# A change to a kernel

A Trainium2 kernel in raw Bass. Each change is traced through the code before it is run; then its result is given, and at the end why.

## The inputs

From the reference program:

~~~python
D_MODEL = 1024
BATCH = 1
SEQ = 512
DEPTH = 1
HEAD_DIM = 64
ROPE_THETA = 10000.0
EPS = 1e-6
NEG_INF = -1e30
DSW_WINDOWS = (128, 512, 2048)
DSW_DILATIONS = (1, 4, 16)
DSW_GROUPS = 3
DSW_HEADS_PER_GROUP = D_MODEL // 128
DSW_HEADS = DSW_GROUPS * DSW_HEADS_PER_GROUP
DSW_QKV_WIDTH = DSW_HEADS * HEAD_DIM
DSW_OUT_WIDTH = DSW_HEADS_PER_GROUP * HEAD_DIM
DIFF_HEADS = D_MODEL // (2 * HEAD_DIM)
DIFF_QK_WIDTH = DIFF_HEADS * 2 * HEAD_DIM
DIFF_V_WIDTH = DIFF_HEADS * 2 * HEAD_DIM
Q_BLOCK = 128
IN_WIDTHS = (DSW_QKV_WIDTH, DSW_QKV_WIDTH, DSW_QKV_WIDTH, DSW_OUT_WIDTH,
             DIFF_QK_WIDTH, DIFF_QK_WIDTH, DIFF_V_WIDTH, DIFF_V_WIDTH,
             2 * D_MODEL)
IN_WIDTH = sum(IN_WIDTHS)
kernel_name = "hybrid_dilated_diff_attention_block"
_drawn_inputs = setup_inputs
def setup_inputs(seed: int = 0) -> dict:
    key = jax.random.key(seed)
    ks = jax.random.split(key, 20)
    D = D_MODEL
    nrm = jax.random.normal
    x = nrm(ks[0], (BATCH, SEQ, D), jnp.float32)
    c = nrm(ks[1], (BATCH, D), jnp.float32)
    positions = (jnp.arange(SEQ, dtype=jnp.int32)[None, :]
                 + jax.random.randint(ks[2], (BATCH, 1), 0, 1024, dtype=jnp.int32))
    w_ada = nrm(ks[3], (DEPTH, D, 3 * D), jnp.float32) * (0.5 * D ** -0.5)
    b_ada = nrm(ks[4], (DEPTH, 3 * D), jnp.float32) * 0.02
    norm_pre = 1.0 + 0.01 * nrm(ks[5], (DEPTH, D), jnp.float32)
    w_in = nrm(ks[6], (DEPTH, D, IN_WIDTH), jnp.float32) * D ** -0.5
    lambda_q1 = nrm(ks[7], (DEPTH, HEAD_DIM), jnp.float32) * 0.1
    lambda_k1 = nrm(ks[8], (DEPTH, HEAD_DIM), jnp.float32) * 0.1
    lambda_q2 = nrm(ks[9], (DEPTH, HEAD_DIM), jnp.float32) * 0.1
    lambda_k2 = nrm(ks[10], (DEPTH, HEAD_DIM), jnp.float32) * 0.1
    diff_subln = 1.0 + 0.01 * nrm(ks[11], (DEPTH, 2 * HEAD_DIM), jnp.float32)
    w_proj_a = nrm(ks[12], (DEPTH, DSW_OUT_WIDTH, D), jnp.float32) * DSW_OUT_WIDTH ** -0.5
    w_proj_b = nrm(ks[13], (DEPTH, DIFF_V_WIDTH, D), jnp.float32) * DIFF_V_WIDTH ** -0.5
    w_out = nrm(ks[14], (DEPTH, D, D), jnp.float32) * D ** -0.5
    norm_post = 1.0 + 0.01 * nrm(ks[15], (DEPTH, D), jnp.float32)
    return {"x": x, "c": c, "positions": positions, "w_ada": w_ada, "b_ada": b_ada,
            "norm_pre": norm_pre, "w_in": w_in, "lambda_q1": lambda_q1, "lambda_k1": lambda_k1,
            "lambda_q2": lambda_q2, "lambda_k2": lambda_k2, "diff_subln": diff_subln,
            "w_proj_a": w_proj_a, "w_proj_b": w_proj_b, "w_out": w_out, "norm_post": norm_post}
def setup_inputs(seed=0):
    import zlib
    import numpy as np
    out = dict(_drawn_inputs(seed))
    spreads = {}
    factors = {'norm_pre': 8.0,
     'lambda_q1': 63.904,
     'lambda_k1': 64.0,
     'lambda_q2': 32.01,
     'lambda_k2': 49.104,
     'diff_subln': 64.0,
     'norm_post': 47.441}
    for name, (base, spread) in spreads.items():
        noise = np.random.default_rng([zlib.crc32(name.encode()), seed]).standard_normal(out[name].shape)
        drawn = base * np.exp(spread * noise) if base else spread * noise
        out[name] = __import__('jax').numpy.asarray(drawn.astype(out[name].dtype))
    for name, factor in factors.items():
        out[name] = (out[name] * factor).astype(out[name].dtype)
    return out
~~~

## The kernel

This version passes the check below. Parts that the changes do not touch are left out, as marked.

~~~python
from contextlib import ExitStack
import numpy as np
import concourse.bass as bass
from concourse import mybir
from concourse.alu_op_type import AluOpType as ALU
ACT = mybir.ActivationFunctionType
F32 = mybir.dt.float32
F32R = mybir.dt.float32r
BF16 = mybir.dt.bfloat16
I32 = mybir.dt.int32
AX_X = mybir.AxisListType.X
P = 128
D = 1024
S = 512
KT = D // P
NT = S // P
HD = 64
BW = 256
EPS = 1e-6
SCALE = HD ** -0.5
NEG = -1e30
LAMBDA_INIT = 0.8 - 0.6
# ... lines 23 to 30 left out
N_WIN, N_DIFF = 6, 4
# ... lines 32 to 36 left out
        self.kind, self.which, self.weights, self.col, self.nk = kind, which, weights, col, nk
# ... lines 38 to 40 left out
        self.kind, self.which = block.kind, block.which
        self.ticks = 1 if block.kind in ("v", "a") else 2
        self.first, self.last = first_tick, first_tick + self.ticks - 1
class Step:
    def __init__(self, s, stage, head, part, hd, tick, late, last):
        self.s, self.stage, self.head, self.part, self.hd, self.last = s, stage, head, part, hd, last
        self.group = group_of(stage)
# ... lines 48 to 54 stand in the diff
        c = n * BW
        stage_block.append(len(blocks))
# ... lines 57 to 66 left out
    for pair in range(2):
# ... lines 68 to 85 left out
        t.last = 7
    t0 = [start_tick[b] for b in stage_block]
    steps, hd = [], 0
    for n in range(STAGES):
        g = group_of(n)
        heads, parts = (2, 4) if g == 3 else (4, 2 if g == 0 else 1)
        pace = {0: 1.25, 1: 2.5, 2: 2.5, 3: 2}[g] if n else 1
        begin = t0[n + 1] + (0 if n else 2) + (g in (1, 2))
        order = [(h, p) for h in range(heads) for p in range(parts)] if g else \
            [(h, p) for pair in (0, 2) for p in range(parts) for h in (pair, pair + 1)]
        for i, (h, p) in enumerate(order):
            first = i - i % 2
            tick, late = begin + int(i * pace), 0
            if g < 3:
                tick = begin + int(first * pace)
                late = i % 2 if g == 0 else int(i * pace) - int(first * pace)
# ... lines 102 to 107 left out
def build(nc, x, c, positions, w_ada, b_ada, norm_pre, w_in, lambda_q1, lambda_k1, lambda_q2,
          lambda_k2, diff_subln, w_proj_a, w_proj_b, w_out, norm_post, rope_rows, out):
    blocks, tiles, start_tick, END, T0, steps = plan()
    NB = len(blocks)
    def by_tick(items, at):
        found = {}
        for i in items:
            found.setdefault(at(i), []).append(i)
        return lambda t: found.get(t, [])
    tiles_done = by_tick(tiles, lambda t: t.last)
    scores_at = by_tick(steps, lambda s: s.scores)
    trans_at = by_tick(steps, lambda s: s.trans)
# ... lines 120 to 131 stand in the diff
    vt_at = by_tick([t for t in tiles if t.kind == "vt"], lambda t: free_turn(t.last + (1 if t.j else 2)))
    N_CH = 4
# ... lines 134 to 162 left out
    turned_no = {}
# ... lines 164 to 192 left out
        if t.kind in "ab":
# ... lines 194 to 197 left out
    Z_DONE = {2 * t.which + t.j: z_no[t.u] + 1 for t in tiles if t.kind == "zd"}
# ... lines 199 to 202 left out
    for stage in range(N_WIN):
# ... lines 204 to 206 left out
    COPIED_BEFORE, n = {}, 0
    for s in steps:
        COPIED_BEFORE[s.s] = n
# ... lines 210 to 212 left out
        if t.kind in "qk":
            mults_of[t.which] = rope_no[t.u]
    v_of = {t.which: v_no[t.u] for t in tiles if t.kind == "v"}
# ... lines 216 to 221 stand in the diff
            return on.enter_context(nc.sbuf_tensor(name, shape, dt))
        def sem(name):
            return ctx.enter_context(nc.semaphore(name))
        proj = ctx.enter_context(nc.psum_tensor("proj", [P, 4, S], F32))
        score = ctx.enter_context(nc.psum_tensor("score", [P, 2, S], F32))
        turned = ctx.enter_context(nc.psum_tensor("turned", [P, S], F32))
        sums = ctx.enter_context(nc.psum_tensor("sums", [P, S], F32))
        def spare(name):
            scope = ExitStack()
# ... lines 231 to 238 left out
        zd = sb("zd", [P, 8, S])
        scope = ExitStack()
        block2_hi = sb("block2_hi", [P, KT, BW], F32R, scope)
# ... lines 242 to 247 stand in the diff
        ones = sb("ones", [P, P])
        cols = sb("cols", [P, 48])
# ... lines 250 to 252 left out
        lam = sb("lam", [P, 8])
        st = sb("st", [P, 64])
        half_c = sb("half_c", [P, 8])
# ... lines 256 to 262 stand in the diff
        ada = [sb(f"ada_{ch}", [P, KT, 2, BW], on=begin) for ch in range(N_CH - 1)]
        rows = sb("rows", [P, P], on=begin)
        begin.close()
# ... lines 266 to 274 left out
        def stage_tensors(parity, on):
            return {
                "q": [sb(f"q_{w}{parity}", [P, 2, S], F32R, on) for w in ("hi", "lo")],
                "k": [sb(f"k_{w}{parity}", [P, 2, S], F32R, on) for w in ("hi", "lo")],
                "v": sb(f"v_{parity}", [P, NT, 2, BW], F32R, on),
# ... lines 280 to 288 stand in the diff
        cos_t = sb("cos_t", [P, S], on=early)
        sin_t = sb("sin_t", [P, S], on=early)
# ... lines 291 to 293 left out
        rope_o = sb("rope_o", [P, S], on=early)
        mask_edge = sb("mask_edge", [P, 2 * P], BF16, on=early)
# ... lines 296 to 301 stand in the diff
        merged = sb("merged", [P, S], on=early)
        mstat = sb("mstat", [P, 12, 32], on=early)
# ... lines 304 to 306 left out
        yd_late = [sb(f"yd_late_{w}", [P, 2, S], F32R) for w in ("hi", "lo")]
# ... lines 308 to 311 left out
        ya = [sb(f"ya_{w}", [P, NT, S], F32R) for w in ("hi", "lo")]
        yd = [sb(f"yd_{w}", [P, 6, S], F32R) for w in ("hi", "lo")]
        stage_mem = lambda n: odd if n % 2 else even
# ... lines 315 to 341 left out
        pow_done = sem("pow_done")
# ... lines 343 to 357 left out
        v_hi_done = sem("v_hi_done")
        vt_copied = sem("vt_copied")
# ... lines 360 to 365 stand in the diff
        mix_exp_done = sem("mix_exp_done")
        ya_hi_done = sem("ya_hi_done")
        yd_hi_done = sem("yd_hi_done")
# ... lines 369 to 385 left out
        z_done = sem("z_done")
        gate_done = sem("gate_done")
        ab_mixed = sem("ab_mixed")
# ... lines 389 to 396 stand in the diff
        shares_done = sem("shares_done")
        out_mean = sem("out_mean")
# ... lines 399 to 405 left out
        t_filled = sem("t_filled")
        pv_done = sem("pv_done")
# ... lines 408 to 444 left out
        lam_in = rows_in[:, 4, 0:4 * HD].rearrange("p (i e) -> p i e", i=4)
# ... lines 446 to 482 left out
        def swapped_wait(engine, tile):
            n = rope_no[tile.u]
            if n < 4:
                engine.wait_ge(first_swapped[n // 2], 64)
            else:
# ... lines 488 to 493 stand in the diff
        @block.sync
        def _(sp):
# ... lines 496 to 614 left out
        def _(pool):
            n_chain = [0]
            def link(ins):
                n_chain[0] += 1
                ins.then_inc(pool_chain, 1)
                pool.wait_ge(pool_chain, n_chain[0])
# ... lines 621 to 677 left out
            for k in (2, 3):
                pool.wait_ge(h_hi_done, k + 1)
                pool.wait_ge(h_f_done, k + 1)
                nc.gpsimd.tensor_tensor(h_lo[:, k, :], h_f[:, k % 2, :], h_hi[:, k, :].bitcast(F32),
                                        ALU.subtract).then_inc(h_lo_pool, 1)
# ... lines 683 to 688 left out
            for t in range(8, LAST_TICK + 1):
                for tile in rope_at(t) if t >= 12 else []:
                    swapped_wait(pool, tile)
                    at = rope_place(tile)[0]
                    nc.gpsimd.tensor_tensor(at, at, cos_t[:], ALU.mult).then_inc(rope_cos_done, 1)
# ... lines 694 to 712 stand in the diff
                    for g in range(3):
                        rows_ = rows_in[:, 2 * g:2 * g + 2, 0:4 * HD].rearrange("p n (h e) -> p n h e", h=4)
                        share = mstat[:, 4 + g, 8 * tt:8 * tt + 8].rearrange("p (n h) -> p n h", n=2)
                        ins = nc.gpsimd.tensor_tensor(rows_, rows_, share.unsqueeze(3).broadcast_to([P, 2, 4, HD]), ALU.mult)
                    link(ins)
                for tt in mix_at(t - 2):
                    sum_ = merged[:].rearrange("p (n f) -> p n f", n=2)
                    part = lambda g: rows_in[:, 2 * g:2 * g + 2, 0:4 * HD]
                    if tt:
                        pool.wait_ge(t_filled, turned_no["ya", tt - 1] + 1)
                    link(nc.gpsimd.tensor_tensor(sum_, part(0), part(1), ALU.add))
                    nc.gpsimd.tensor_tensor(sum_, sum_, part(2), ALU.add).then_inc(merged_done, 1)
# ... lines 725 to 746 left out
        def _(act):
# ... lines 748 to 821 left out
            def rope_copy(tile):
# ... lines 823 to 826 left out
                nc.scalar.activation(rope_place(tile)[0], proj[:, tile.u % 4, :], ACT.Copy,
                                     scale=SCALE if tile.kind == "q" else 1.0).then_inc(rope_copied, 1)
            def rope_cut(tile):
# ... lines 830 to 834 left out
                nc.scalar.activation(dst[:, tile.j, :], rope_sum(tile), ACT.Copy).then_inc(rope_hi_done, 1)
            def leave_bank(tile):
# ... lines 837 to 842 left out
                act.wait_ge(proj_done, tile.u + 1)
                if tile.kind == "vt":
# ... lines 845 to 851 stand in the diff
                        act.wait_ge(pv_done, last_step[tile.which - 2] + 1)
                    dst = stage_mem(tile.which)["v"]
                    if tile.which == 0:
                        if tile.j % 2:
                            nc.scalar.activation(dst[:, tile.j - 1:tile.j + 1, 0, :], first_v(tile.j // 2), ACT.Copy).then_inc(v_hi_done, 2)
                    else:
                        nc.scalar.activation(dst[:, tile.j, 0, :], bank[:, 0:BW], ACT.Copy).then_inc(v_hi_done, 1)
                elif tile.kind == "zd":
                    nc.scalar.activation(zd[:, 2 * tile.which + tile.j, :], bank, ACT.Tanh, scale=0.5).then_inc(tanh_done, 1)
                elif tile.kind == "za":
                    nc.scalar.activation(za[:, 2 * tile.which + tile.j, :], bank, ACT.Tanh, scale=0.5).then_inc(tanh_done, 1)
# ... lines 863 to 871 left out
            def exps(s):
# ... lines 873 to 875 left out
                if s.group == 3:
                    for i in range(2):
                        ins = nc.scalar.activation(score[:, 0, :] if i == 0 else probs[:, s.s % 2, 1, :], score[:, i, :], ACT.Exp,
                                                   bias=dstat[:, s.s % 2, i:i + 1],
                                                   accum_out=den0(s) if i == 0 else dstat[:, s.s % 2, 3:4])
                else:
                    n = 2 if s.group == 0 else 4
                    w = S // n
                    for i in range(n):
                        qt = 2 * s.part + i if s.group == 0 else i
                        ins = nc.scalar.activation(
                            probs[:, s.s % 2, 0, i * w:(i + 1) * w], score[:, s.s % 2, i * w:(i + 1) * w], ACT.Exp,
                            bias=rows_out[:, qt, 4 * HD + s.head:4 * HD + s.head + 1],
                            accum_out=rows_out[:, qt, 4 * HD + 4 + s.head:4 * HD + 5 + s.head])
# ... lines 890 to 898 stand in the diff
                act.wait_ge(t_filled, turned_no["vt", tile.u] + 1)
                nc.scalar.activation(vt_parts(0, tile), turned[:].rearrange("p (c e) -> p c e", c=4),
# ... lines 901 to 914 stand in the diff
                for tile in tiles[2 * pair:2 * pair + 2]:
# ... lines 916 to 921 stand in the diff
                    cut_hi(half)
                for s in scores_at(t):
# ... lines 924 to 929 left out
                for s in trans_at(t):
# ... lines 931 to 936 stand in the diff
                    act.wait_ge(mix_diff, 1)
                    nc.scalar.activation(mstat[:, 4:7, :], mstat[:, 1:4, :], ACT.Exp).then_inc(mix_exp_done, 1)
                if t == ya_split_tick:
                    act.wait_ge(pv_done, last_step[STAGES - 2] + 1)
                    act.wait_ge(t_read, turned_no["ya", NT - 1] + 1)
                    act.wait_ge(rope_lo_done, mults_of[STAGES - 1] + 1)
                    for m in range(NT):
                        nc.scalar.activation(ya[0][:, m, :], za[:, m, :], ACT.Copy).then_inc(ya_hi_done, 1)
                if t > ya_split_tick and n_y < 6:
                    cut_y(n_y)
                    n_y += 1
                for s in y_at(t):
                    if diff_ends.index(s) == 7:
                        act.wait_ge(pv_done, len(steps))
                        cut_y(6)
                        cut_y(7)
                for tile in tiles_done(t):
                    if tile.kind == "b":
                        n = 2 * tile.which + tile.j
                        act.wait_ge(ab_mixed, B_MIXED[n])
                        if n == 0:
                            act.wait_ge(pv_done, len(steps))
                            act.wait_ge(t_read, turned_no["gate", 0])
                        nc.scalar.activation(g_hi[:, n, :], gates[:, tile.which % 2, tile.j, :], ACT.Copy).then_inc(g_hi_done, 1)
            act.wait_ge(gate_row_done, 1)
            for tt in range(NT):
                for n_h, i in enumerate((1, 0)):
# ... lines 964 to 966 left out
                    nc.scalar.activation(za[:, i, :], proj[:, 2 * (tt % 2) + i, :], ACT.Square,
                                         accum_out=st[:, 24 + 2 * tt + i:25 + 2 * tt + i]).then_inc(out_squares, 1)
        @block.vector
        def _(dve):
            n_chain = [0]
            def link(ins):
                n_chain[0] += 1
                ins.then_inc(chain, 1)
                dve.wait_ge(chain, n_chain[0])
# ... lines 976 to 1051 left out
            link(ts_(distance[:], distance[:], 3, None, ALU.bitwise_and))
            ts_(mask_class[:], distance[:], 0.0, NEG, ALU.is_gt, ALU.mult).then_inc(mask_done, 1)
# ... lines 1054 to 1060 stand in the diff
            def lambda_end():
                dve.wait_ge(act_lam, 1)
                link(tt_(lam[:, 4:5], lam[:, 2:3], lam[:, 3:4], ALU.subtract))
                link(ts_(lam[:, 5:6], lam[:, 4:5], LAMBDA_INIT, -1.0, ALU.add, ALU.mult))
# ... lines 1065 to 1076 stand in the diff
                dve.wait_ge(rope_copied, n + 1)
                if n == 0:
# ... lines 1079 to 1081 left out
            def rope_turn(tile):
# ... lines 1083 to 1086 left out
                at, other = rope_place(tile)
                tt_(other, other, sin_t[:], ALU.mult).then_inc(rope_sin_done, 1)
            def rope_add(tile):
                n = rope_no[tile.u]
                at, other = rope_place(tile)
# ... lines 1092 to 1117 left out
                elif tile.kind in ("zd", "za"):
                    slot = (zd if tile.kind == "zd" else za)[:, 2 * tile.which + tile.j, :]
# ... lines 1120 to 1154 left out
            def join(s):
# ... lines 1156 to 1159 left out
                link(nc.vector.tensor_reduce(d[:, 6:7], factors, AX_X, ALU.mult))
                stt(out=probs[:, s.s % 2, 0, :], in0=probs[:, s.s % 2, 1, :], scalar=d[:, 6:7], in1=score[:, 0, :],
# ... lines 1162 to 1186 stand in the diff
                else:
# ... lines 1188 to 1211 stand in the diff
                m = lambda i: mstat[:, i, :].rearrange("p (t n h) -> p t n h", t=NT, n=2)
                link(tt_(m(0), small(0, 0), small(1, 0), ALU.min))
# ... lines 1214 to 1245 left out
            for t in range(8, LAST_TICK + 1):
# ... lines 1247 to 1260 left out
                for s in scores_at(t):
                    if s.group == 3:
                        join(s)
# ... lines 1264 to 1271 stand in the diff
                    if kk == 0:
                        ts_(gate_row[:], piece, silu_c[:, 1, 0:1], None, ALU.mult).then_inc(piece_added, 1)
                    else:
                        dve.wait_ge(piece_added, kk)
                        stt(out=gate_row[:], in0=piece, scalar=silu_c[:, 1, kk:kk + 1], in1=gate_row[:],
                            op0=ALU.mult, op1=ALU.add).then_inc(piece_added, 1)
                for tile in tiles_done(t):
                    if tile.b != 2:
                        leave_bank(tile)
# ... lines 1281 to 1297 stand in the diff
                    dve.wait_ge(t_filled, turned_no["gate", i] + 1)
                    dve.wait_ge(gate_rows_loaded, 32)
                    half = gate_row[:, i * S:(i + 1) * S]
                    r = za[:].rearrange("p (r a) s -> p r (a s)", r=2)[:, :, i * S:(i + 1) * S]
                    tt_(r[:, 0, :], turned[:], r[:, 0, :], ALU.add).then_inc(t_read, 1)
                    dve.wait_ge(t_read, turned_no["gate", i] + 1)
                    if i == 0:
                        dve.wait_ge(t_filled, turned_no["gate", 1] + 1)
                    ins = tt_(half, r[:, 0, :], r[:, 1, :], ALU.mult)
                    if i == 1:
                        ins.then_inc(gate_row_done, 1)
                if t > ya_split_tick and n_y < 6:
                    dve.wait_ge(yd_hi_done, n_y + 1)
                    tt_(yd_at(1, n_y), zd[:, n_y, :], yd_at(0, n_y).bitcast(F32), ALU.subtract).then_inc(yd_lo_done, 1)
                    n_y += 1
                for s in y_at(t):
                    if diff_ends.index(s) == 7:
                        for n in (6, 7):
                            dve.wait_ge(yd_hi_done, n + 1)
                            tt_(yd_at(1, n), zd[:, n, :], yd_at(0, n).bitcast(F32), ALU.subtract).then_inc(yd_lo_done, 1)
            dve.wait_ge(yd_lo_done, 8)
            dve.wait_ge(gate_row_done, 1)
            for tt in range(NT):
                if tt >= 2:
                    dve.wait_ge(out_stored[tt % 2], 32)
                for n_h, i in enumerate((1, 0)):
                    dve.wait_ge(out_squares, 2 * tt + n_h + 1)
                    if n_h == 1:
                        link(tt_(st[:, 32 + tt:33 + tt], st[:, 24 + 2 * tt:25 + 2 * tt], st[:, 25 + 2 * tt:26 + 2 * tt], ALU.add))
                        ts_(st[:, 36 + tt:37 + tt], st[:, 32 + tt:33 + tt], 1.0 / D, EPS, ALU.mult, ALU.add).then_inc(out_mean, 1)
# ... lines 1328 to 1332 left out
                for i in (1, 0):
                    at = zd[:, 4 + 2 * (tt % 2) + i, :]
# ... lines 1335 to 1337 left out
        def _(pe):
# ... lines 1339 to 1392 left out
            def turn_bank(key):
                if turned_no[key]:
                    pe.wait_ge(t_read, turned_no[key])
            def trans(s):
# ... lines 1397 to 1400 left out
                    pe.wait_ge(exp_done, s.s + 1)
                for m in range(4):
# ... lines 1403 to 1431 stand in the diff
                    mm(both, hi[:, col:col + P],
                       v[:, kt, :, col0:col0 + width], start=first, stop=False, skip_group_check=True)
# ... lines 1434 to 1445 stand in the diff
                for m in range(NT):
                    ins = nc.tensor.transpose(turned[:, m * P:(m + 1) * P], merged[:, m * P:(m + 1) * P], ident[:])
                ins.then_inc(t_filled, 1)
            def vt_turn(tile):
# ... lines 1450 to 1456 stand in the diff
                pe.wait_ge(piece_added, KT)
                mm(turned[:], ones[:], gate_row[:, i * S:(i + 1) * S], start=True, stop=True).then_inc(t_filled, 1)
# ... lines 1459 to 1579 left out
            for t in range(8, LAST_TICK + 1):
# ... lines 1581 to 1587 left out
                for s in trans_at(t):
                    trans(s)
# ... lines 1590 to 1596 stand in the diff
                    gate_sum(i)
                for tile in vt_at(t):
                    vt_turn(tile)
            def out_products(tt, b, ks):
                col = (b - NB) * BW
                dst = proj[:, 2 * (tt % 2):2 * (tt % 2) + 2, :].rearrange("p a s -> p (a s)")[:, col:col + BW]
                for k in ks:
# ... lines 1604 to 1607 left out
                    hi, lo = w_place((b, k // 4))
# ... lines 1609 to 1632 left out
def kernel(**inputs):
# ... lines 1634 to 1637 left out
    for name in _INS + ['rope_rows']:
        a = np.ascontiguousarray(inputs[name] if name in inputs else rope_constants())
        arrays[f"in_{name}"] = a
        args.append(nc.dram_tensor(f"in_{name}", a.shape, mybir.dt.from_np(a.dtype), kind="ExternalInput").ap())
    args.append(nc.dram_tensor("out_0", (1, S, D), F32, kind="ExternalOutput").ap())
# ... lines 1643 to 1645 left out
~~~

## The check

Each version is built for the chip and then run in the instruction-level simulator with its race detector on. The run must end, and the outputs must be finite and agree with the reference within bounds. A version can fail by a data race, a semaphore race, a deadlock, NaN or inf, wrong values, a read of memory that it has not written, or a refusal by the build. The simulator fills memory that was never written with NaN and refuses most reads of bytes that still belong to an earlier tile. The race detector takes semaphore waits and drains, with what follows from them, as order. Queue order serves between TensorE's matmuls and transposes, except in the row-tile case below; on another engine it does not order a compute instruction's write after an earlier compute instruction's read, whatever the distance. It also counts as data races, when nothing orders them, two engines on one PSUM bank and 32-partition quadrant, reads included; two matmuls from different row tiles of one tiling mode into one bank and quadrant; and two Pool instructions in which different Q7 cores both read or both write the same 16 partitions, the cores being counted from each operand's start partition. A wait on an engine's compute instruction covers its earlier compute instructions. Most reads of SBUF or PSUM bytes last written under another tensor's name are refused, padding included.

## Change 1, to the kernel above

~~~diff
--- before.py
+++ after.py
@@ -48,7 +48,7 @@
         self.scores, self.trans, self.pv = tick, tick + late + 1, tick + late + 2
         self.twin = None
         self.rows = slice(HD * (head % 2), HD * (head % 2) + HD)
-        self.copies = self.group or head % 2
+        self.copies = self.group in (1, 2) or (self.group == 0 and head % 2)
 def plan():
     blocks, stage_block = [], []
     for n in range(N_WIN):
@@ -120,12 +120,17 @@
     pv_at = by_tick(steps, lambda s: s.pv)
     head_ends = [s for s in steps if s.last]
     diff_ends = [s for s in head_ends if s.group == 3]
-    scale_at = by_tick(diff_ends, lambda s: s.pv + 3)
+    head_lo_at = by_tick(diff_ends, lambda s: s.pv + 1)
     def free_turn(tick):
         while trans_at(tick):
             tick += 1
         return tick
-    y_at = by_tick(diff_ends, lambda s: free_turn(s.pv + 4))
+    y_at = by_tick(diff_ends, lambda s: free_turn(s.pv + 2))
+    cols_at = by_tick(diff_ends, lambda s: s.pv + 3)
+    norm_at = by_tick(diff_ends, lambda s: s.pv + 4)
+    store_at = by_tick(diff_ends, lambda s: s.pv + 5)
+    load_at = by_tick(diff_ends, lambda s: s.pv + 6)
+    final_at = by_tick(diff_ends, lambda s: s.pv + 7)
     mix_tick = [T0[6] + 16, T0[7] + 20, T0[7] + 28, T0[7] + 36]
     mix_at = by_tick(range(NT), lambda tt: mix_tick[tt])
     mix_turn_at = by_tick(range(NT), lambda tt: free_turn(mix_tick[tt] + (4 if tt else 8)))
@@ -216,6 +221,8 @@
     vt_of = {t.which: t.u for t in tiles if t.kind == "vt"}
     weights = {"in": w_in[0], "pa": w_proj_a[0], "pb": w_proj_b[0], "out": w_out[0]}
     scratch = nc.dram_tensor("window_rows", (N_WIN, S, OW), F32, kind="Internal").ap()
+    share_rows = nc.dram_tensor("share_rows", (2 * N_DIFF, S), F32, kind="Internal").ap()
+    rstd_rows = nc.dram_tensor("rstd_rows", (2 * N_DIFF, S), F32, kind="Internal").ap()
     trig_rows = nc.dram_tensor("trig_rows", (NT, HD // 2, 3, P), F32, kind="Internal").ap()
     with ExitStack() as ctx:
         def sb(name, shape, dt=F32, on=ctx):
@@ -242,6 +249,9 @@
         scope.close()
         za = sb("za", [P, NT, S])
         block2_lo = [spare("block2_lo0")]
+        scope = ExitStack()
+        square_lo, square_hi = (sb(f"square_{w}", [P, S], F32R, scope) for w in ("lo", "hi"))
+        scope.close()
         gate_row = sb("gate_row", [P, D])
         ident = sb("ident", [P, P])
         ident_b = sb("ident_b", [P, P], BF16)
@@ -256,7 +266,7 @@
         dstat = sb("dstat", [P, 2, 8])
         ystat = sb("ystat", [P, 10, 4])
         dens = sb("dens", [P, 2, 3, 4])
-        junk = sb("junk", [P, P])
+        share = sb("share", [P, P], F32R)
         distance = sb("distance", [P, P], I32)
         begin = ExitStack()
         x_in = sb("x_in", [P, NT, D], on=begin)
@@ -280,9 +290,12 @@
             }
         late = ExitStack()
         probs = sb("probs", [P, 2, 2, S], on=late)
-        at_hi = sb("at_hi", [P, 2, S], F32R, on=late)
+        scope = ExitStack()
+        sb("ahead_of_copy", [P, 2, S], F32, scope)
+        vt_copy = sb("vt_copy", [P, 2, S], F32, scope)
+        scope.close()
+        at_hi = sb("at_hi", [P, 4, S], F32R, on=late)
         at_lo = sb("at_lo", [P, 2, S], F32R, on=late)
-        head_sums = sb("head_sums", [P, 2, S], on=late)
         odd = stage_tensors(1, late)
         early = ExitStack()
         even = stage_tensors(0, early)
@@ -296,6 +309,9 @@
         mask_band = sb("mask_band", [P, 2 * P], BF16, on=early)
         mask_near = sb("mask_near", [P, P], BF16, on=early)
         mask_class = sb("mask_class", [P, P], BF16, on=early)
+        scope = ExitStack()
+        at_lo2 = sb("at_lo2", [P, 2, S], F32R, scope)
+        scope.close()
         rows_out = sb("rows_out", [P, NT, OW], on=early)
         block2_lo.append(spare("block2_lo1"))
         rows_in = sb("rows_in", [P, N_WIN, OW], on=early)
@@ -360,6 +376,7 @@
         vt_hi_done = sem("vt_hi_done")
         tanh_done = sem("tanh_done")
         exp_done = sem("exp_done")
+        share_done = sem("share_done")
         t_hi_done = sem("t_hi_done")
         sums_copied = sem("sums_copied")
         squares_done = sem("squares_done")
@@ -389,8 +406,13 @@
         max_done = sem("max_done")
         joined = sem("joined")
         t_read = sem("t_read")
-        peak_done = sem("peak_done")
-        y_scaled = sem("y_scaled")
+        square_lo_done = sem("square_lo_done")
+        row_stored = sem("row_stored")
+        row_landed = sem("row_landed")
+        rstd_stored = sem("rstd_stored")
+        rstd_landed = sem("rstd_landed")
+        head_read = sem("head_read")
+        head_done = sem("head_done")
         piece_added = sem("piece_added")
         gate_row_done = sem("gate_row_done")
         mix_diff = sem("mix_diff")
@@ -488,6 +510,15 @@
                 engine.wait_ge(swapped[n % 4], 64 * (n // 4))
         def den0(s):
             return dens[:, s.hd % 2, 0, s.part:s.part + 1]
+        square = gate_row[:, 0:S]
+        def at_place(s):
+            n = s.part if s.group == 3 else s.s % 2
+            return at_hi[:, n, :], at_lo[:, n, :] if n < 2 else at_lo2[:, n - 2, :]
+        def at_free(engine, s):
+            if s.group == 3:
+                engine.wait_ge(pv_done, s.s - s.part)
+            elif s.s >= 2:
+                engine.wait_ge(pv_done, s.s - 1)
         def yd_at(i, k):
             return yd[i][:, k, :] if k < 6 else yd_late[i][:, k - 6, :]
         block = ctx.enter_context(nc.Block())
@@ -694,19 +725,20 @@
                 for half in prep_at(t):
                     if half[0] < NB:
                         cut_lo(half)
-                for s in pv_at(t - 1):
-                    if s.last and s.group == 3:
-                        n = diff_ends.index(s)
-                        y = lambda i: ystat[:, i, :]
-                        pts, ptt = nc.gpsimd.tensor_scalar, nc.gpsimd.tensor_tensor
-                        pool.wait_ge(squares_done, NT * (n + 1))
-                        link(pts(y(4), y(3), 1.0 / P, lam[:, 7:8], ALU.mult, ALU.add))
-                        link(ptt(y(5), y(4), half_c[:, 0:4], ALU.pow))
-                        link(ptt(y(6), y(3), y(8), ALU.mult))
-                        link(ptt(y(6), y(6), y(8), ALU.mult))
-                        link(pts(y(6), y(6), 1.0, None, ALU.is_lt))
-                        link(ptt(y(6), y(6), y(2), ALU.mult))
-                        ptt(y(5), y(5), y(6), ALU.mult).then_inc(pow_done, 1)
+                for s in norm_at(t):
+                    n = diff_ends.index(s)
+                    y = lambda i: ystat[:, i, :]
+                    den = dens[:, s.hd % 2, 0, :]
+                    pts, ptt = nc.gpsimd.tensor_scalar, nc.gpsimd.tensor_tensor
+                    pool.wait_ge(row_landed, 16 * (n + 1))
+                    link(ptt(y(0), den, den, ALU.mult))
+                    link(pts(y(1), y(0), lam[:, 7:8], None, ALU.mult))
+                    link(ptt(y(1), y(1), y(3), ALU.add))
+                    link(ptt(y(1), y(1), half_c[:, 0:4], ALU.pow))
+                    link(pts(y(0), y(0), st[:, 60:61], None, ALU.mult))
+                    link(ptt(y(0), y(3), y(0), ALU.subtract))
+                    link(pts(y(0), y(0), 0.0, 2.0 ** -32, ALU.is_lt, ALU.mult))
+                    ptt(y(1), y(1), y(0), ALU.mult).then_inc(pow_done, 1)
                 for tt in mix_at(t - 1):
                     pool.wait_ge(rows_in_loaded, 16 * (tt + 1))
                     pool.wait_ge(shares_done, 1)
@@ -845,7 +877,7 @@
                     n = vt_no[tile.u]
                     if n >= 2:
                         act.wait_ge(t_filled, turned_no["vt", vt_tiles[n - 2].u] + 1)
-                    nc.scalar.activation(head_sums[:, tile.j, :].rearrange("p (c i) -> p c i", c=4),
+                    nc.scalar.activation(vt_copy[:, tile.j, :].rearrange("p (c i) -> p c i", c=4),
                                          bank.rearrange("p (i c) -> p c i", c=4), ACT.Copy).then_inc(vt_copied, 1)
                 elif tile.kind == "v":
                     if tile.which >= 2:
@@ -890,9 +922,8 @@
                 ins.then_inc(exp_done, 1)
             def turned_hi(s):
                 act.wait_ge(t_filled, turned_no["step", s.s] + 1)
-                if s.s >= 2:
-                    act.wait_ge(pv_done, s.s - 1)
-                nc.scalar.activation(at_hi[:, s.s % 2, :], turned[:], ACT.Copy).then_inc(t_hi_done, 1)
+                at_free(act, s)
+                nc.scalar.activation(at_place(s)[0], turned[:], ACT.Copy).then_inc(t_hi_done, 1)
             def vt_hi(tile):
                 if tile.which >= 2:
                     act.wait_ge(pv_done, last_step[tile.which - 2] + 1)
@@ -901,14 +932,33 @@
                                      ACT.Copy).then_inc(vt_hi_done, 1)
             def head_squares(s):
                 n = diff_ends.index(s)
-                act.wait_ge(peak_done, n + 1)
-                for qt in range(NT):
-                    ins = nc.scalar.activation(junk[:], head_sums[:, s.hd % 2, qt * P:(qt + 1) * P], ACT.Square,
-                                               scale=ystat[:, 2, qt:qt + 1], accum_out=ystat[:, 3, qt:qt + 1])
-                    ins.then_inc(squares_done, 1)
-                    act.wait_ge(squares_done, NT * n + qt + 1)
+                act.wait_ge(head_read, n + 1)
+                act.wait_ge(head_done, n)
+                nc.scalar.activation(square, sums[:], ACT.Square, scale=st[:, 58:59]).then_inc(squares_done, 1)
+                act.wait_ge(squares_done, 2 * n + 1)
+                nc.scalar.activation(square_hi[:], square, ACT.Copy).then_inc(squares_done, 1)
+            def norm_rows(s):
+                n = diff_ends.index(s)
+                act.wait_ge(t_filled, turned_no["y", s.hd] + 1)
+                if n:
+                    act.wait_ge(pow_done, n)
+                nc.scalar.activation(gate_row[0:1, S:2 * S], turned[0:1, :], ACT.Copy).then_inc(t_read, 1)
+                act.wait_ge(t_read, turned_no["y", s.hd] + 1)
+                act.dma_start(share_rows[n:n + 1, :], gate_row[0:1, S:2 * S]).then_inc(row_stored, 16)
+            def norm_cols(s):
+                n = diff_ends.index(s)
+                act.wait_ge(row_stored, 16 * (n + 1))
+                act.dma_start(ystat[:, 3, :], share_rows[n].rearrange("(c p) -> p c", p=P), allow_slow_non_contiguous=True).then_inc(row_landed, 16)
+            def norm_store(s):
+                n = diff_ends.index(s)
+                act.wait_ge(pow_done, n + 1)
+                act.dma_start(rstd_rows[n].rearrange("(c p) -> p c", p=P), ystat[:, 1, :], allow_slow_non_contiguous=True).then_inc(rstd_stored, 16)
+            def norm_load(s):
+                n = diff_ends.index(s)
+                act.wait_ge(rstd_stored, 16 * (n + 1))
+                act.dma_start(square, rstd_rows[n].partition_broadcast(P)).then_inc(rstd_landed, 16)
             def cut_y(n):
-                act.wait_ge(t_read, turned_no["y", diff_ends[n].hd] + 1)
+                act.wait_ge(head_done, n + 1)
                 nc.scalar.activation(yd_at(0, n), zd[:, n, :], ACT.Copy).then_inc(yd_hi_done, 1)
             for pair in range(2):
                 cut_hi(halves[6 + pair])
@@ -916,6 +966,7 @@
                     rope_copy(tile)
             act.wait_ge(lam_dots, 1)
             nc.scalar.activation(lam[:, 2:4], lam[:, 0:2], ACT.Exp).then_inc(act_lam, 1)
+            nc.scalar.activation(share[:], ones[:], ACT.Copy, scale=1.0 / P).then_inc(share_done, 1)
             n_y = 0
             for t in range(8, LAST_TICK + 1):
                 for half in prep_at(t):
@@ -931,6 +982,14 @@
                     turned_hi(s)
                 for tile in vt_at(t):
                     vt_hi(tile)
+                for s in y_at(t):
+                    norm_rows(s)
+                for s in cols_at(t):
+                    norm_cols(s)
+                for s in store_at(t):
+                    norm_store(s)
+                for s in load_at(t):
+                    norm_load(s)
                 for tile in rope_add_at(t):
                     rope_cut(tile)
                 if t == mix_tick[0]:
@@ -1054,7 +1113,7 @@
             def lambda_dots():
                 dve.wait_ge(small_loaded, 64)
                 for i in range(2):
-                    link(nc.vector.tensor_tensor_reduce(out=junk[:, 0:HD], in0=lam_in[:, 2 * i, :], in1=lam_in[:, 2 * i + 1, :],
+                    link(nc.vector.tensor_tensor_reduce(out=gate_row[:, 0:HD], in0=lam_in[:, 2 * i, :], in1=lam_in[:, 2 * i + 1, :],
                                                         scale=1.0, scalar=0.0, op0=ALU.mult, op1=ALU.add,
                                                         accum_out=lam[:, i:i + 1]))
                 nc.vector.tensor_copy(lam[:, 6:7], lam[:, 0:1]).then_inc(lam_dots, 1)
@@ -1065,12 +1124,12 @@
                 link(ts_(st[:, 56:57], lam[:, 5:6], -1.0, 1.0, ALU.mult, ALU.max))
                 link(tt_(st[:, 56:57], st[:, 56:57], lam[:, 5:6], ALU.max))
                 link(nc.vector.reciprocal(st[:, 57:58], st[:, 56:57]))
-                link(ts_(lam[:, 7:8], st[:, 57:58], st[:, 57:58], EPS, ALU.mult, ALU.mult))
-                link(ts_(st[:, 56:57], st[:, 56:57], 2.0 ** -64, None, ALU.mult))
-                link(nc.vector.tensor_copy(ystat[:, 1, :], st[:, 57:58].broadcast_to([P, 4])))
-                link(nc.vector.tensor_copy(ystat[:, 8, :], st[:, 56:57].broadcast_to([P, 4])))
+                link(ts_(st[:, 58:59], st[:, 57:58], 2.0 ** -32, None, ALU.mult))
+                link(ts_(lam[:, 7:8], st[:, 58:59], st[:, 58:59], EPS, ALU.mult, ALU.mult))
+                link(ts_(st[:, 59:60], st[:, 57:58], 2.0 ** 28, None, ALU.mult))
+                link(stt(out=st[:, 60:61], in0=st[:, 59:60], scalar=2.0, in1=st[:, 59:60], op0=ALU.mult, op1=ALU.mult))
                 link(nc.vector.tensor_copy(dens[:, :, 1, :], lam[:, 5:6].unsqueeze(2).broadcast_to([P, 2, 4])))
-                link(ts_(cols[:, 41:42], cols[:, 40:41], 0.5 * (1.0 - LAMBDA_INIT), None, ALU.mult))
+                link(ts_(cols[:, 41:42], cols[:, 40:41], 0.5 * (1.0 - LAMBDA_INIT), st[:, 57:58], ALU.mult, ALU.mult))
             def first_cos(tile):
                 n = rope_no[tile.u]
                 dve.wait_ge(proj_done, tile.u + 1)
@@ -1162,25 +1221,16 @@
                     op0=ALU.mult, op1=ALU.add).then_inc(joined, 1)
             def turned_lo(s):
                 dve.wait_ge(t_hi_done, s.s + 1)
-                if s.s >= 2:
-                    dve.wait_ge(pv_done, s.s - 1)
-                tt_(at_lo[:, s.s % 2, :], turned[:], at_hi[:, s.s % 2, :].bitcast(F32),
-                    ALU.subtract).then_inc(t_read, 1)
+                at_free(dve, s)
+                hi, lo = at_place(s)
+                tt_(lo, turned[:], hi.bitcast(F32), ALU.subtract).then_inc(t_read, 1)
             def vt_lo(tile):
                 dve.wait_ge(vt_hi_done, vt_no[tile.u] + 1)
                 tt_(vt_parts(1, tile), turned[:].rearrange("p (c e) -> p c e", c=4), vt_parts(0, tile).bitcast(F32),
                     ALU.subtract).then_inc(t_read, 1)
             def copy_sums(s):
                 dve.wait_ge(pv_done, s.s + 1)
-                if s.group == 3:
-                    n = diff_ends.index(next(e for e in diff_ends if e.hd == s.hd))
-                    if n >= 2:
-                        dve.wait_ge(t_filled, turned_no["y", s.hd - 2] + 1)
-                    at = 2 * P * (s.part % 2)
-                    nc.vector.tensor_reduce(head_sums[:, s.hd % 2, s.part * P:(s.part + 1) * P],
-                                            sums[:, at:at + 2 * P].rearrange("p (w e) -> p e w", w=2),
-                                            AX_X, ALU.add).then_inc(sums_copied, 1)
-                elif s.group == 0:
+                if s.group == 0:
                     nc.vector.tensor_reduce(rows_out[:, 2 * s.part:2 * s.part + 2, (s.head - 1) * HD:(s.head + 1) * HD],
                                             sums[:].rearrange("p (w t e) -> p t e w", w=2, t=2),
                                             AX_X, ALU.add).then_inc(sums_copied, 1)
@@ -1188,24 +1238,21 @@
                     nc.vector.tensor_reduce(rows_out[:, :, s.head * HD:(s.head + 1) * HD],
                                             sums[:].rearrange("p (t w e) -> p t e w", t=NT, w=2),
                                             AX_X, ALU.add).then_inc(sums_copied, 1)
-            def peak(s):
+            def head_gate(s):
                 n = diff_ends.index(s)
-                dve.wait_ge(sums_copied, COPIED_BEFORE[s.s] + 1)
-                link(nc.vector.reciprocal(ystat[:, 0, :], dens[:, s.hd % 2, 0, :]))
-                nc.vector.tensor_reduce(ystat[:, 2, :], ystat[:, 0:2, :].rearrange("p a q -> p q a"), AX_X,
-                                        ALU.mult).then_inc(peak_done, 1)
-            def scale_head(s):
+                dve.wait_ge(pv_done, s.s + 1)
+                dve.wait_ge(z_done, Z_DONE[n])
+                stt(out=zd[:, n, :], in0=sums[:], scalar=cols[:, 41:42], in1=zd[:, n, :],
+                    op0=ALU.mult, op1=ALU.mult).then_inc(head_read, 1)
+            def head_lo(s):
                 n = diff_ends.index(s)
-                dve.wait_ge(pow_done, n + 1)
-                for qt in range(NT):
-                    rows_ = head_sums[:, s.hd % 2, qt * P:(qt + 1) * P]
-                    ts_(rows_, rows_, ystat[:, 5, qt:qt + 1], None, ALU.mult).then_inc(y_scaled, 1)
-            def gate_head(s):
+                dve.wait_ge(squares_done, 2 * n + 2)
+                tt_(square_lo[:], square, square_hi[:].bitcast(F32), ALU.subtract).then_inc(square_lo_done, 1)
+            def head_norm(s):
                 n = diff_ends.index(s)
-                dve.wait_ge(t_filled, turned_no["y", s.hd] + 1)
-                dve.wait_ge(z_done, Z_DONE[n])
-                stt(out=zd[:, n, :], in0=turned[:], scalar=cols[:, 41:42], in1=zd[:, n, :],
-                    op0=ALU.mult, op1=ALU.mult).then_inc(t_read, 1)
+                dve.wait_ge(rstd_landed, 16 * (n + 1))
+                dve.wait_ge(head_read, n + 1)
+                tt_(zd[:, n, :], zd[:, n, :], square, ALU.mult).then_inc(head_done, 1)
             def merge_weights():
                 dve.wait_ge(mix_in_loaded, 16 * NT)
                 small = lambda g, at: mix_in[:, :, 2 * g:2 * g + 2, at:at + 4]
@@ -1264,8 +1311,6 @@
                 for tile in rope_at(t):
                     if tile.u >= 4:
                         rope_turn(tile)
-                for s in scale_at(t):
-                    scale_head(s)
                 for kk in piece_at(t):
                     dve.wait_ge(piece_loaded[kk % 2], 16 * (kk // 2 + 1))
                     piece = piece_place(kk)
@@ -1281,17 +1326,19 @@
                 for half in prep_at(t) if t >= start_tick[NB - 2] else []:
                     if half[0] >= NB:
                         out_lo(half)
+                for s in head_lo_at(t):
+                    head_lo(s)
                 for s in trans_at(t):
                     turned_lo(s)
                 for s in pv_at(t):
                     if s.copies:
                         copy_sums(s)
                     if s.last and s.group == 3:
-                        peak(s)
+                        head_gate(s)
                 for tile in vt_at(t):
                     vt_lo(tile)
-                for s in y_at(t):
-                    gate_head(s)
+                for s in final_at(t):
+                    head_norm(s)
                 if t == mix_tick[0]:
                     merge_weights()
                 for i in gate_row_at(t):
@@ -1403,29 +1450,41 @@
                     ins = nc.tensor.transpose(turned[:, m * P:(m + 1) * P], probs[:, s.s % 2, 0, m * P:(m + 1) * P], ident[:])
                 ins.then_inc(t_filled, 1)
             def pv(s):
+                if s.group == 3 and not s.last:
+                    return
                 pe.wait_ge(t_read, turned_no["step", s.s] + 1)
-                if s.head == 0 and s.part == 0:
+                if s.head == 0 and s.part == (NT - 1 if s.group == 3 else 0):
                     if s.stage in v_of:
                         pe.wait_ge(v_lo_done, v_of[s.stage] + 1)
                     else:
                         pe.wait_ge(t_read, turned_no["vt", vt_of[s.stage]] + 1)
+                v = stage_mem(s.stage)["v"]
+                if s.group == 3:
+                    n = diff_ends.index(s)
+                    pe.wait_ge(sums_copied, COPIED_BEFORE[s.s])
+                    pe.wait_ge(squares_done, 2 * n)
+                    pe.wait_ge(head_read, n)
+                    for kt in range(NT):
+                        keys_ = slice(kt * P, (kt + 1) * P)
+                        v_hi, v_lo = (v[:, kt, w, s.head * P:(s.head + 1) * P] for w in range(2))
+                        mm(sums[:], v_hi, at_hi[:, :, keys_], start=kt == 0, stop=False, skip_group_check=True)
+                        for i, pair in enumerate((at_lo, at_lo2)):
+                            mm(sums[:, 2 * P * i:2 * P * (i + 1)], v_hi, pair[:, :, keys_], start=False, stop=False, skip_group_check=True)
+                        ins = mm(sums[:], v_lo, at_hi[:, :, keys_], start=False, stop=kt == NT - 1, skip_group_check=True)
+                    ins.then_inc(pv_done, NT)
+                    return
                 if COPIED_BEFORE[s.s] and (s.group or s.head % 2 == 0):
                     pe.wait_ge(sums_copied, COPIED_BEFORE[s.s])
-                v = stage_mem(s.stage)["v"]
-                hi, lo = at_hi[:, s.s % 2, :], at_lo[:, s.s % 2, :]
-                if s.group == 3:
-                    width, col0 = P, s.head * P
-                    products_ = [(kt * P, kt, 2 * P * (s.part % 2), kt == 0, kt == NT - 1) for kt in range(NT)]
-                else:
-                    width, col0 = HD, s.head * HD
-                    n_q = 2 if s.group == 0 else 4
-                    products_ = []
-                    for i in range(n_q):
-                        qt = 2 * s.part + i if s.group == 0 else i
-                        keys = [(qt - 1) % NT, qt] if s.group == 0 else [qt]
-                        for m, kt in enumerate(keys):
-                            to = qt * P if s.group else i * P + (s.head % 2) * HD
-                            products_.append(((i * len(keys) + m) * P, kt, to, m == 0, m == len(keys) - 1))
+                hi, lo = at_place(s)
+                width, col0 = HD, s.head * HD
+                n_q = 2 if s.group == 0 else 4
+                products_ = []
+                for i in range(n_q):
+                    qt = 2 * s.part + i if s.group == 0 else i
+                    keys = [(qt - 1) % NT, qt] if s.group == 0 else [qt]
+                    for m, kt in enumerate(keys):
+                        to = qt * P if s.group else i * P + (s.head % 2) * HD
+                        products_.append(((i * len(keys) + m) * P, kt, to, m == 0, m == len(keys) - 1))
                 for col, kt, to, first, last in products_:
                     both = sums[:].rearrange("p (w a) -> p w a", w=2)[:, :, to:to + HD] if s.group == 0 else \
                         sums[:, to:to + 2 * width].rearrange("p (w e) -> p w e", w=2)
@@ -1434,12 +1493,14 @@
                     ins = mm(sums[:, to:to + width], lo[:, col:col + P], v[:, kt, 0, col0:col0 + width],
                              start=False, stop=last, skip_group_check=True)
                 ins.then_inc(pv_done, 1)
-            def head_turn(s):
+            def head_share(s):
+                n = diff_ends.index(s)
                 turn_bank(("y", s.hd))
-                pe.wait_ge(y_scaled, NT * (diff_ends.index(s) + 1))
-                for qt in range(NT):
-                    ins = nc.tensor.transpose(turned[:, qt * P:(qt + 1) * P], head_sums[:, s.hd % 2, qt * P:(qt + 1) * P], ident[:])
-                ins.then_inc(t_filled, 1)
+                if n == 0:
+                    pe.wait_ge(share_done, 1)
+                pe.wait_ge(square_lo_done, n + 1)
+                mm(turned[0:1, :], share[:, 0:1], square_hi[:], start=True, stop=False)
+                mm(turned[0:1, :], share[:, 0:1], square_lo[:], start=False, stop=True).then_inc(t_filled, 1)
             def merged_turn(tt):
                 turn_bank(("ya", tt))
                 pe.wait_ge(merged_done, tt + 1)
@@ -1450,7 +1511,7 @@
                 turn_bank(("vt", tile.u))
                 pe.wait_ge(vt_copied, vt_no[tile.u] + 1)
                 for m in range(NT):
-                    ins = nc.tensor.transpose(turned[:, m * P:(m + 1) * P], head_sums[:, tile.j, m * P:(m + 1) * P], ident[:])
+                    ins = nc.tensor.transpose(turned[:, m * P:(m + 1) * P], vt_copy[:, tile.j, m * P:(m + 1) * P], ident[:])
                 ins.then_inc(t_filled, 1)
             def gate_sum(i):
                 turn_bank(("gate", i))
@@ -1590,7 +1651,7 @@
                 for s in pv_at(t):
                     pv(s)
                 for s in y_at(t):
-                    head_turn(s)
+                    head_share(s)
                 for tt in mix_turn_at(t):
                     merged_turn(tt)
                 for i in gate_row_at(t):
~~~

### Trace

1. Hunks in order.
- `self.copies`: group 3 steps no longer copy, so `sums_copied` and `COPIED_BEFORE` count only windows.
- Tick tables: `scale_at` goes. `head_lo_at` is pv+1, `y_at` moves from pv+4 to pv+2, and `cols_at`, `norm_at`, `store_at`, `load_at`, `final_at` are pv+3 to pv+7.
- DRAM `share_rows`, `rstd_rows` [8, 512].
- SBUF: `square_lo`, `square_hi` scoped ahead of `gate_row`; `share` replaces `junk`; `vt_copy` scoped ahead of `at_hi`; `at_hi` grows to four slots; `head_sums` goes; `at_lo2` scoped ahead of `rows_out`.
- Semaphores: `peak_done`, `y_scaled` go; `share_done`, `square_lo_done`, `row_stored`, `row_landed`, `rstd_stored`, `rstd_landed`, `head_read`, `head_done` come.
- Helpers `square`, `at_place`, `at_free`.
- Pool: `norm_at` chain on `ystat`.
- ACT: `vt_copy`, new `turned_hi`, `head_squares`, four `norm_*` functions, and `cut_y` waits on `head_done`.
- DVE: `lambda_dots` scratch moves to `gate_row[:, 0:HD]`, new constants in `st`, `head_gate`, `head_lo`, `head_norm`.
- PE: `pv` for group 3 runs once per head; `head_share` replaces `head_turn`.

2. `pv_done` count. Non-last group 3 steps return at once, and the last does `ins.then_inc(pv_done, NT)`, adding 4 for parts 0 to 3. With first diff step number N, after the first head `pv_done` is N+4, and `copy_sums`-style waits on `s.s + 1` at part 3 need N+4. `at_free` in group 3 waits `s.s - s.part`: N for head 0, N+4 for head 1, N+28 for head 7. Each is reached when the prior head's products end, and the matmul group reads slots 0 to 3 only after `t_read` of part 3. The count closes.

3. The head products. `mm(sums[:], v_hi, at_hi[:, :, keys_], ...)` has moving shape 4 by 128 = 512 columns, one bank. The `at_lo` and `at_lo2` products each cover 256 columns at 0 and 256. Only `kt == 0` starts, over the whole bank, so the later products accumulate. Before the next head, PE waits `squares_done >= 2n` and `head_read >= n`, which cover ACT's and DVE's reads of `sums`. ACT and DVE both read that bank; `head_squares` waits `head_read >= n+1`, so those reads are ordered. This part holds.

4. Where do `square`, `square_lo` and `square_hi` lie? The scope closes before `gate_row`, so with stack allocation `square_lo` (2 KiB) lies on `gate_row[:, 0:S]` and `square_hi` on `gate_row[:, S:2S]`. In one head: ACT writes `square` under the name gate_row, then `square_hi`; DVE after `squares_done >= 2n+2` reads both and writes `square_lo` in place; PE reads both after `square_lo_done`; ACT after `t_filled` writes `gate_row[0:1, S:2S]` and sends it; `norm_load` overwrites `square` by DMA after `rstd_stored`, far behind PE's reads. `head_norm` reads `square` under gate_row, as the DMA wrote it. Names match at every read.

5. Is `act.wait_ge(head_done, n)` met for heads 0 to 6? Pace in group 3 is 2 ticks a step and 4 steps a head, so ends within a stage are about 8 ticks apart. Head n's `norm_load` is at pv+6 and the next head's squares at about pv+8. ACT therefore issues the load first. For middle heads, the chain `norm_rows` (pv+2), `norm_cols` (pv+3), Pool (pv+4), `norm_store` (pv+5), `norm_load` (pv+6), `head_norm` (pv+7) runs forward in program order on every engine.

6. The new wait in `cut_y`: `act.wait_ge(head_done, n + 1)`. Formerly it waited for the read that followed the head's turn, which was issued in the `y_at` tick itself. Who calls it? Two places on ACT: one per tick for `n_y < 6` after `ya_split_tick`, and the unchanged lines
`for s in y_at(t): if diff_ends.index(s) == 7: act.wait_ge(pv_done, len(steps)); cut_y(6); cut_y(7)`.
Question: at that point, has ACT issued everything that head 7's `head_done` needs? Let V be head 7's pv tick. It is the last step's, so no transpose follows it and `free_turn(V + 2)` stays V+2. At tick V+2 ACT runs `norm_rows(7)` and, later in the same body, `cut_y(6)` and `cut_y(7)`.
`cut_y(6)` needs `head_done >= 7`. Head 6's load is at its pv+6, about V−2, so it passes.
`cut_y(7)` needs `head_done >= 8`. The only increment is `tt_(zd[:, n, :], ..., square, ...).then_inc(head_done, 1)` in `head_norm`, one per head, so the eighth is head 7's. It waits `rstd_landed >= 16 * 8 = 128`. That semaphore rises only by 16 in `norm_load`, whose eighth call is at `load_at`, tick V+6, on ACT. Before it, `norm_cols(7)` at V+3 and `norm_store(7)` at V+5 are on ACT too.

7. Can anything let ACT get to tick V+3 while held at V+2? The Trainium skill says ScalarE's queue is strict FIFO, and that a DMA's semaphore wait happens on the issuing sequencer; the three DMAs stand later in ACT's own stream behind the held instruction. `row_landed` stays at 112, so Pool's chain for n = 7 waits on 128; `pow_done` stays at 7; DVE in `head_norm(7)` waits `rstd_landed` at 112 of 128. In fact DVE stops earlier: its own `y_at` lines at V+2 wait `yd_hi_done >= 8`, which `cut_y(7)` gives, while `head_norm(7)` stands at V+7. So there are two cycles, and each is independent of timing.

8. The `n_y` loop: `cut_y(0..5)` need `head_done` 1 to 6 at ticks `ya_split_tick + 1` to `+6`. The definition of `ya_split_tick` is left out, so whether one of these stops sooner stays unsettled; it would be the same kind of stop.

9. `gate_row` has another owner: `ts_(gate_row[:], piece, ...)` at `piece_at`, a table left out. If pieces begin before the last heads finish, values would be spoiled or a race reported. Not decided by printed lines.

10. `lambda_dots` now writes `gate_row[:, 0:HD]`. `block2_lo0` was opened by `spare` in the same place, so it may share these bytes with a low weight half read by PE. The lines of `spare` and the first phase are left out, so the overlap in time cannot be settled. It remains a possible race before the stop.

11. `at_lo2` (4 KiB) starts where `rows_out` starts after its scope closes, so it overlays `rows_out` bytes. `turned_lo` for parts 2 and 3 waits only `pv_done` and `t_hi_done`. The last window rows must have been stored by then; the store waits are left out. Possible only. `vt_copy` lies ahead in the same manner, over the later slots of `at_hi`; its writers in ACT wait for `proj_done` and, from the third `vt` tile on, for the transposes.

12. Operands: the Pool instructions touch SBUF only; `share[:, 0:1]` gives one output partition from partition 0; `share` is filled before `share_done`. Nothing illegal is visible.

13. Weighing: the stop at tick V+2 follows from printed lines on every schedule, with ACT held in `cut_y(7)` ahead of its own `norm_cols`, `norm_store` and `norm_load`. The overlays in steps 9 to 11 are only possible races, resting on unseen lines. The forecast is that the run does not end.

Verdict before the run: it deadlocks (chance of passing: 3 in 100).

### Result

The version failed with a data race.

~~~text
RaceCondition: Single-core race (core 0)
WRITE(yd_hi) without proper synchronization with prior op READ(at_lo2) which is PE instruction #3411, but this WRITE is only synchronized with PE instructions through #3396.
Prior Instruction I-8855 :  PE Matmult out=[dt.float32@sums_set+256:[[512, 128], [1, 256]]] in=[dt.float32r@at_lo2_set:[[1024, 128], [512, 2], [1, 128]], dt.float32r@v_1_set:[[2048, 128], [1, 128]]] start_tensor_calc=False stop_tensor_calc=False tile_size=(128, 128) tile_position=(0, 0) 
Current Instruction I-2776 : ACT Activation wait:S[head_done]>=4 out=[dt.float32r@yd_hi_set+1536:[[3072, 128], [1, 512]]] in=[dt.float32@zd_set+1536:[[4096, 128], [1, 512]], 0, 1, 0] func=ActivationFunctionType.Copy  update:S[yd_hi_done]++1
~~~

## Trying a fix

The WRITE is ACT's `cut_y(3)`: `head_done` 4 and element offset 1536 = 3 * 512. The READ is PE #3411, a head product over `at_lo2`; PE is ordered only through #3396. `v_1` and completed heads 0 to 3 leave head 6 or 7, in stage 9. The change put `at_lo2` in `early` memory, which `yd` reuses while stage 9 runs. The old wait for even-stage `pv_done` no longer frees those bytes. Waiting inside the per-tick loop could stop ACT before later probabilities, so the cuts belong after `pv_done >= len(steps)`. Moving only chunk 3 could leave neighbouring overlaps. Step 6 also finds the circular wait behind that place: head 7's remaining normalisation must be issued before its cut.

~~~diff
--- before.py
+++ after.py
@@ -127,9 +127,11 @@
         return tick
     y_at = by_tick(diff_ends, lambda s: free_turn(s.pv + 2))
-    cols_at = by_tick(diff_ends, lambda s: s.pv + 3)
-    norm_at = by_tick(diff_ends, lambda s: s.pv + 4)
-    store_at = by_tick(diff_ends, lambda s: s.pv + 5)
-    load_at = by_tick(diff_ends, lambda s: s.pv + 6)
-    final_at = by_tick(diff_ends, lambda s: s.pv + 7)
+    def after_pv(lag):
+        return by_tick(diff_ends, lambda s: s.pv + (2 if s is diff_ends[-1] else lag))
+    cols_at = after_pv(3)
+    norm_at = after_pv(4)
+    store_at = after_pv(5)
+    load_at = after_pv(6)
+    final_at = after_pv(7)
     mix_tick = [T0[6] + 16, T0[7] + 20, T0[7] + 28, T0[7] + 36]
     mix_at = by_tick(range(NT), lambda tt: mix_tick[tt])
@@ -1002,12 +1004,9 @@
                     for m in range(NT):
                         nc.scalar.activation(ya[0][:, m, :], za[:, m, :], ACT.Copy).then_inc(ya_hi_done, 1)
-                if t > ya_split_tick and n_y < 6:
-                    cut_y(n_y)
-                    n_y += 1
                 for s in y_at(t):
                     if diff_ends.index(s) == 7:
                         act.wait_ge(pv_done, len(steps))
-                        cut_y(6)
-                        cut_y(7)
+                        for n in range(8):
+                            cut_y(n)
                 for tile in tiles_done(t):
                     if tile.kind == "b":
@@ -1354,11 +1353,7 @@
                     if i == 1:
                         ins.then_inc(gate_row_done, 1)
-                if t > ya_split_tick and n_y < 6:
-                    dve.wait_ge(yd_hi_done, n_y + 1)
-                    tt_(yd_at(1, n_y), zd[:, n_y, :], yd_at(0, n_y).bitcast(F32), ALU.subtract).then_inc(yd_lo_done, 1)
-                    n_y += 1
                 for s in y_at(t):
                     if diff_ends.index(s) == 7:
-                        for n in (6, 7):
+                        for n in range(8):
                             dve.wait_ge(yd_hi_done, n + 1)
                             tt_(yd_at(1, n), zd[:, n, :], yd_at(0, n).bitcast(F32), ALU.subtract).then_inc(yd_lo_done, 1)
~~~

Every `yd` write now follows the last `at_lo2` read. For head 7, row, column, Pool, store and load work all stand at pv + 2 before the cuts, closing step 6's cycle; counts and space stay unchanged. Projection products reading early chunks likely start later than this. The main risk is the hidden `piece_at` table: pieces written into `gate_row` while heads use it as `square` would conflict. Step 10's overlay is also open. Chance of passing: 48 in 100.

The patched version passed the check.

The pass confirms that holding all eight cuts until `pv_done >= len(steps)` cures the overlay fault; the patched version was not run on a chip. It gives up overlapping six cuts with the last stage, chunks clear of `at_lo2` included, and head 7's spread over ticks. Moving head 7's normalisation was not tested alone. "Projection products reading early chunks likely start later than this" was a guess at left-out lines.

## Why change 1 failed

The detector wants every reader of the old bytes ordered before the write that reuses them; that rule is the message's. Before the change, low parts lay only in `at_lo`, on `late`, and `v_1` is on `late` too, so the last stage's products read no `early` bytes.

A chip could be harmed: the Trainium skill's page on the architecture says that engines run in parallel and that unsynced concurrent access to the same memory is a real hazard, and `cut_y(3)` may land before PE has read the low part. `turned_lo` of a later head could also overwrite `yd` (not run).

The trace in hindsight. Step 11 went wrong. It noted that `at_lo2` overlays `early` bytes but asked only about `rows_out`, the earlier owner, and closed as "Possible only". It never asked who takes those bytes later. `yd = [sb(f"yd_{w}", [P, 6, S], F32R) ...]` comes after the `early` tensors, while `at_lo2` serves the last stage's heads too.

Step 8 walked `cut_y(0..5)` for `head_done` only and never asked what they overwrite.

The stop of steps 6 and 7 stands by the printed lines, though no run shows it; the patched version puts the rest of head 7's normalisation ahead of its cut. Step 13 ranked the stop first, but `cut_y(3)` precedes `cut_y(7)` in ACT's order, so the race is met first.

The patched version keeps the overlays of steps 10 and 11 and passed, so neither is a fault there. It keeps `square = gate_row[:, 0:S]` too, but it also moves head 7's work to earlier ticks, so the pass clears step 9 only for that schedule.

To carry over. When a new tensor is laid over a region that a later phase reuses, list the later owners as well as the earlier ones, and check that the waits guarding the reuse also cover the new tensor's last read.
